# A change to a kernel

A Trainium2 kernel in raw Bass. Each change is traced through the code before it is run; then its result is given, and at the end why.

## The inputs

From the reference program:

~~~python
D_MODEL = 1024
BATCH = 1
SEQ = 1024
DEPTH = 1
DEC_BATCH = 1
DEC_SEQ = 64
PAST_LEN = 512
CHUNK = 64
D_MIX = D_MODEL
D_CONV = D_MIX // 4
D_ATT = D_MIX // 2
D_SC = D_MIX - D_CONV - D_ATT
N_HEADS_B = 8
HEAD_DIM_B = D_ATT // N_HEADS_B
CONV_A_WIDTH = 31
CONV_C_WIDTH = 3
BAND_CHUNKS = 8
BAND_PAST = BAND_CHUNKS * CHUNK
REL_CLIP = 128
N_REL = 2 * REL_CLIP + 1
N_MEM = 256
N_HEADS_X = 4
HEAD_DIM_X = D_MODEL // N_HEADS_X
D_FF = 4 * D_MODEL
EPS = 1e-6
NEG = -1e30
IN_COLS = 2 * D_CONV + 3 * D_ATT + 3 * D_SC
SPLITS = (D_CONV, 2 * D_CONV, 2 * D_CONV + D_ATT, 2 * D_CONV + 2 * D_ATT, 2 * D_CONV + 3 * D_ATT,
          2 * D_CONV + 3 * D_ATT + D_SC, 2 * D_CONV + 3 * D_ATT + 2 * D_SC)
kernel_name = 'hybrid_streaming_encoder_step'
~~~

The reference program's inputs, by name, type and shape:

~~~text
x_prompt: float32 [1, 1024, 1024]
x_sample: float32 [1, 64, 1024]
cache_conv_a: float32 [1, 1, 30, 256]
cache_band_k: float32 [1, 1, 512, 8, 64]
cache_band_v: float32 [1, 1, 512, 8, 64]
cache_conv_c: float32 [1, 1, 2, 256]
cache_mem_k: float32 [1, 1, 256, 4, 256]
cache_mem_v: float32 [1, 1, 256, 4, 256]
mem_prompt: float32 [1, 256, 1024]
norm_mix: float32 [1, 1024]
w_in: float32 [1, 1024, 2816]
conv_a_w: float32 [1, 31, 256]
conv_a_b: float32 [1, 256]
ln_a_g: float32 [1, 256]
ln_a_b: float32 [1, 256]
q_norm: float32 [1, 64]
k_norm: float32 [1, 64]
rel_bias: float32 [1, 8, 257]
conv_c_w: float32 [1, 3, 256]
out_norm: float32 [1, 1024]
w_out: float32 [1, 1024, 1024]
norm_x: float32 [1, 1024]
norm_mem: float32 [1, 1024]
w_xq: float32 [1, 1024, 1024]
w_xk: float32 [1, 1024, 1024]
w_xv: float32 [1, 1024, 1024]
xq_norm: float32 [1, 256]
xk_norm: float32 [1, 256]
w_xo: float32 [1, 1024, 1024]
norm_ff: float32 [1, 1024]
w_up: float32 [1, 1024, 4096]
w_down: float32 [1, 4096, 1024]
~~~

## The kernel

This version passes the check below. Parts that the changes do not touch are left out, as marked.

~~~python
from contextlib import ExitStack
import numpy as np
import concourse.bass as bass
from concourse import mybir
F32 = mybir.dt.float32
F32R = mybir.dt.float32r
ACT = mybir.ActivationFunctionType
ALU = mybir.AluOpType
AX = mybir.AxisListType
P = 128
D = 1024
KT = D // P
SEQ, DEC = 1024, 64
NCH = 3
CH = 364
T = NCH * CH
TOK = SEQ + DEC
NMEM = 256
# ... lines 19 to 22 left out
BLK = [128 * b for b in range(8)] + [T - 128]
BC = [(0, 384, (0, 1, 2)), (384, 768, (3, 4, 5)), (768, T, (6, 7, 8))]
_cols = {}
# ... lines 26 to 29 left out
    _cols[_name] = _n
    _n += _w
NPAR = _n
S_MEM, S_IN, S_OUT, S_XQ, S_XO, S_UP = 0, 16, 38, 46, 54, 62
# ... lines 34 to 53 left out
        self.tile_read = sem("tile_read")
        self.stat_done = sem("stat_done")
        self.stat_read = sem("stat_read")
        self.rc_done = sem("rc_done")
        self.bc_done = sem("bc_done")
        self.bc_used = sem("bc_used")
# ... lines 60 to 86 left out
        self.xa_nrm = sem("xa_nrm")
        self.ya_sig = sem("ya_sig")
        self.ya_done = sem("ya_done")
        self.gn_done = sem("gn_done")
# ... lines 91 to 100 left out
        self.cq_rc = sem("cq_rc")
        self.gq_ready = sem("gq_ready")
        self.rx_ready = sem("rx_ready")
# ... lines 104 to 118 left out
        self.pt_lo = sem("pt_lo")
        self.pv_done = sem("pv_done")
        self.o_used = sem("o_used")
# ... lines 122 to 125 left out
        self.b_lo = sem("b_lo")
# ... lines 127 to 133 left out
        self.xkv_lo = sem("xkv_lo")
# ... lines 135 to 159 left out
def build(nc, xT, memT, slabs, par, rbrev, ctxa, ctxc, kcT, vc, mkcT, mvc,
          o_y, o_ca, o_cc, o_k, o_v, o_kc, o_vc, o_mk, o_mv):
    ctx = ExitStack()
    with ctx:
        base = (nc.sbuf_base + 31) // 32 * 32
        TB = 4 * T
        A0, B0, Y0, W0 = base, base + 16 * TB, base + 32 * TB, base + 40 * TB
        R0 = W0 + 3 * 8192
        def at(name, shape, dt, off):
            return nc.alloc_sbuf_tensor_at(name, shape, dt, offset=off, align_bytes=16)
# ... lines 170 to 172 left out
        B = [at("B_hi", [P, KT * T], F32R, B0), at("B_lo", [P, KT * T], F32R, B0 + 8 * TB)]
# ... lines 174 to 181 left out
        ID = at("ident", [P, P], F32, c0)
        ONE = at("ones", [P, 2], F32, c0 + 512)
        SEL = at("half_sel", [P, 2], F32, c0 + 544)
        PAR = at("params", [P, NPAR], F32, c0 + 576)
# ... lines 186 to 189 left out
        CKC = at("ck_rstd", [P, 8], F32, c1 + 160)
        CQR = at("cq_root", [P, 8, 9, 2], F32, c1 + 192)
        CQC = at("cq_rstd", [P, 8, 9, 2], F32, c1 + 192 + 576)
        EPSC = at("eps", [P, 1], F32, c1 + 192 + 1152)
        GQ = at("gq_scaled", [P, 3], F32, c1 + 192 + 1184)
# ... lines 195 to 200 left out
        MSQ = at("mem_sq", [P, 8, NMEM], F32, B0 + 24576)
        KV = at("mem_kv", [P, 16, NMEM], F32, B0 + 32768)
        VMN = at("mem_v", [P, 2, D], F32, B0 + 49152)
        MSUM = at("mem_sum", [P, NMEM], F32, B0 + 57344)
        RM = at("mem_rstd", [P, NMEM], F32, B0 + 60416)
        RAWM = at("w_raw_mem", [P, 2, D], F32, B0 + 61440)
        def slot(name, i, dt=F32):
            return at(name, [P, T], dt, B0 + i * TB)
        UEW = CA + SEQ + CA + DEC
        UE = at("ua_ext", [P, 2, UEW], F32, B0)
        CAW = UEW - CA
# ... lines 212 to 218 stand in the diff
            o = A0 + 8 * r * TB
            AT.append(BandOperands(
                Q=[at(f"q_hi{r}", [P, T], F32R, o), at(f"q_lo{r}", [P, T], F32R, o + TB)],
                K=[at(f"k_hi{r}", [P, T], F32R, o + 2 * TB), at(f"k_lo{r}", [P, T], F32R, o + 3 * TB)],
# ... lines 223 to 227 left out
        SS = [at(f"scores{r}", [P, 2, 640], F32, B0 + 5120 * r) for r in range(2)]
        BIAS = [at("bias0", [P, 2, 640], F32, B0 + 10240), at("bias1", [P, 2, 640], F32, W0 + 18432)]
        PT = [[at(f"pt_{n}{r}", [P, 4, 256], F32R, W0 + 4096 * (2 * r + x)) for x, n in enumerate(("hi", "lo"))]
              for r in range(2)]
# ... lines 232 to 237 stand in the diff
        ext_d = nc.dram_tensor("bias_ext_d", [8, 768], F32, kind="Internal").ap()
# ... lines 239 to 242 left out
        W2 = [at("w_hi_b", [P, 2, D], F32R, A0 + 2 * TB + 8192), at("w_lo_b", [P, 2, D], F32R, A0 + 2 * TB + 16384)]
        XSQ = [at(f"xq_sq{i}", [P, T], F32, B0 + (6 + i) * TB) for i in range(2)]
        CX, XR = [], []
        for h, (q0, kv0) in enumerate(((B0 + 2 * TB, B0 + 10 * TB), (A0 + 8 * TB, A0 + 12 * TB), (A0, A0 + 4 * TB))):
            CX.append(CrossOperands(
                Q=[at(f"xq_hi{h}", [P, 2 * T], F32R, q0), at(f"xq_lo{h}", [P, 2 * T], F32R, q0 + 2 * TB)],
                KV=[at(f"xkv_hi{h}", [P, 4, 512], F32R, kv0), at(f"xkv_lo{h}", [P, 4, 512], F32R, kv0 + 8192)]))
            XR.append(at(f"xkv_raw{h}", [P, 4, 512], F32, kv0 + 8192))
        CX, XR = CX + CX[1:2], XR + XR[1:2]
        XPT = [at("xpt_hi", [P, 2, 512], F32R, W0 + 8192), at("xpt_lo", [P, 2, 512], F32R, W0 + 8192 + 4096)]
        XS = at("x_scores", [P, 2, 2, NMEM], F32, W0 + 16384)
        HID = TT
        def y(i):
            return Y[:, i * T:(i + 1) * T]
        Y4, Y5 = y(4), y(5)
        PS = ctx.enter_context(nc.psum_tensor("ps", [P, 8, 512], F32))
# ... lines 259 to 263 left out
        def par_col(name, i=0):
            return PAR[:, _cols[name] + i:_cols[name] + i + 1]
        def ps_tile(par):
            return PS[:, 3 * par:3 * par + 3, 0:CH]
        def chunks(ap):
# ... lines 269 to 287 left out
        def dve_split2(e, sl, par):
            e.wait_ge(s.w_hi, sl + 1)
            e.tensor_tensor(W2[1][:, par], RAW2[:, par], W2[0][:, par].bitcast(F32), ALU.subtract).then_inc(s.w_lo, 1)
        def cache_lo(e, j):
            r = AT[j % 2]
            for n, (dst, src) in enumerate(((r.KC, RKC[:, :]), (r.VC, RVC[:, :, :]))):
                e.wait_ge(s.kc_hi, 2 * j + n + 1)
                full = (slice(None),) * len(dst[0].shape)
                e.tensor_tensor(dst[1][full], src, dst[0][full].bitcast(F32), ALU.subtract).then_inc(s.kc_lo, 1)
# ... lines 297 to 311 left out
        def pe_part(e, par, wpar, X, ks, W=None, k0=0, woff=0, first=True, last=True, kwait=None):
            wh, wl = W or (WH, WL)
            for n, k in enumerate(ks):
                if kwait is not None:
                    kwait(k)
                w = slice(woff + k * P, woff + (k + 1) * P)
                for m, (wt, xt) in enumerate(((wh, X[0]), (wh, X[1]), (wl, X[0]))):
                    for c in range(NCH):
                        col = (k0 + k) * T + c * CH
                        ins = e.matmul(PS[:, 3 * par + c, 0:CH], wt[:, wpar, w], xt[:, col:col + CH],
                                       start=(first and n == 0 and m == 0), stop=(last and n == len(ks) - 1 and m == 2))
            if last:
                ins.then_inc(s.tile_done, 1)
# ... lines 325 to 332 left out
            def used(self, n):
                return n - self.other
        def pe_stat(e, cnt, pairs, rhs, bc_seen):
            if cnt.stat:
                e.wait_ge(s.stat_read, cnt.stat)
            if bc_seen:
                e.wait_ge(s.bc_used, bc_seen)
            for b, t0 in enumerate(BLK):
                for n, src in enumerate(pairs):
                    ins = e.matmul(PS[:, 6, 2 * b:2 * b + 2], src[:, t0:t0 + P], rhs[:, :],
                                   start=(n == 0), stop=(n == len(pairs) - 1))
            ins.then_inc(s.stat_done, 1)
            cnt.stat += 1
        def pe_bcast(e, cnt, src, first_wait=None, chunks=(0, 1, 2)):
            def used(n):
                e.wait_ge(s.bc_used, cnt.used(n))
            if first_wait is not None:
                first_wait()
            for c in chunks:
                lo, hi, blocks = BC[c]
                n = cnt.bc
                if c == 0:
                    used(n)
                if c == 1:
                    e.wait_ge(s.stat_read, cnt.stat)
                if c == 2:
                    used(n - 1)
                bank = 6 if c == 1 else 7
                for b in blocks:
                    ins = e.transpose(PS[:, bank, BLK[b] - lo:BLK[b] - lo + P], src(b), ID[:, :])
                ins.then_inc(s.bc_done, 1)
                cnt.bc += 1
        def act_bcast(e, cnt, dst):
            for c, (lo, hi, blocks) in enumerate(BC):
                bank = 6 if c == 1 else 7
                e.wait_ge(s.bc_done, cnt.bc + 1)
                e.activation(dst[:, lo:hi], PS[:, bank, 0:hi - lo], ACT.Copy).then_inc(s.bc_used, 1)
                cnt.bc += 1
        def act_root(e, cnt, dim):
            e.wait_ge(s.stat_done, cnt.stat + 1)
            if cnt.rc:
                e.wait_ge(s.rc_done, cnt.rc)
            e.activation(CRT[:, :], PS[:, 6, 0:18:2], ACT.Sqrt, bias=EPSC[:, :], scale=1.0 / dim)\
                .then_inc(s.stat_read, 1)
            cnt.stat += 1
            cnt.rc += 1
# ... lines 379 to 393 left out
        CUM = [0]
# ... lines 395 to 409 left out
        def xexps(u):
# ... lines 411 to 418 stand in the diff
            return g * 8 + (S_UP + (8 if not isinstance(g, int) or g < N_G - 1 else 4))
# ... lines 420 to 423 left out
        K_AC, K_O = (6, 7, 0, 1), (2, 3, 4, 5)
# ... lines 425 to 427 left out
        def _(sp):
# ... lines 429 to 479 left out
        def _(g):
# ... lines 481 to 525 left out
                g.dma_start(o_cc[1, i], y(i)[:, T - CC:T]).then_inc(s.state_out, 16)
            def load_bias(j):
# ... lines 528 to 534 stand in the diff
                    g.wait_ge(s.bias_in, 16 * j)
                g.dma_start(BIAS[j % 2][:, :, :], bass.AP(rep_d.tensor, 2 * j * 768 + 127,
# ... lines 537 to 540 left out
                g.memset(BIAS[j % 2][0:64, :, 576:640], BIG).then_inc(s.bias_ready, 1)
                g.wait_ge(s.bias_ready, 2 * j + 1)
# ... lines 543 to 549 stand in the diff
                g.dma_start(RKC[:, :], kcT[j]).then_inc(s.cache_in, 16)
                g.dma_start(RVC[:, :, :], vc[:, :, j * P:(j + 1) * P].rearrange("a p n -> p a n")).then_inc(s.cache_in, 16)
            g.wait_ge(s.tile_read, S_IN + 22)
# ... lines 553 to 596 left out
        def _(e):
# ... lines 598 to 651 left out
            for n in range(4):
                e.wait_ge(s.mv_tr, n + 1)
                e.activation(VMN[:, n // 2, (n % 2) * 512:(n % 2) * 512 + 512], PS[:, 6 + n % 2, :], ACT.Copy)\
# ... lines 655 to 658 left out
            def group_sq(n, tiles, ready, cnt_ready):
                e.wait_ge(ready, cnt_ready)
# ... lines 661 to 666 stand in the diff
                    group_sq(0, (y(6), y(7)), s.yc_done, 4)
                if i == 11:
                    act_root(e, cnt, 256)
                if i == 12:
                    act_bcast(e, cnt, BCC)
                if 11 <= i <= 18:
                    j = i - 11
                    e.wait_ge(s.tile_read, S_IN + 10 + j + 1)
                    e.wait_ge(s.stat_done, cnt.stat)
                    e.activation(TT[:, :], QKV[j][:, :], ACT.Square).then_inc(s.qk_sq, 1)
                    e.wait_ge(s.stat_done, cnt.stat + 1)
# ... lines 678 to 680 left out
                if i == 19:
                    e.wait_ge(s.stat_done, cnt.stat + 1)
                    e.activation(CRT[:, :], PS[:, 6, 0:18:2], ACT.Copy, scale=1.0 / 256).then_inc(s.stat_read, 1)
                    cnt.stat += 1
                    act_bcast(e, cnt, BCM)
                    group_sq(1, (y(0), y(1)), s.xa_sub, 2)
                if i == 20:
                    act_root(e, cnt, 256)
                    act_bcast(e, cnt, BCV)
                    for h in range(2):
                        e.wait_ge(s.xa_nrm, h + 1)
# ... lines 692 to 703 stand in the diff
                if j >= 2:
                    e.wait_ge(s.pv_done, 9 * (j - 1))
                e.activation(r.KC[0][:, :], RKC[:, :], ACT.Copy).then_inc(s.kc_hi, 1)
                e.activation(r.VC[0][:, :, :], RVC[:, :, :], ACT.Copy).then_inc(s.kc_hi, 1)
            def q_hi(j):
                e.wait_ge(s.q_nrm, 3 * j + 3)
                e.activation(AT[j % 2].Q[0][:, :], QKV[j][:, :], ACT.Copy).then_inc(s.qk2_hi, 1)
            def k_hi(j):
                e.wait_ge(s.k_nrm, 3 * j + 3)
                e.activation(AT[j % 2].K[0][:, :], QKV[4 + j][:, :], ACT.Copy).then_inc(s.qk2_hi, 1)
            def v_hi(j, c):
                r = AT[j % 2]
                e.wait_ge(s.bc_done, N_ACT_BC + 9 * j + 7 + c)
                bank = 6 if c == 1 else 7
                nb = 3 if c < 2 else 2
                e.activation(r.V[0][:, 3 * c:3 * c + nb], PS[:, bank, 0:nb * P].rearrange("p (b n) -> p b n", n=P),
                             ACT.Copy).then_inc(s.v_hi, 1)
                if c == 2:
                    e.activation(r.V[0][0:64, 8], PS[0:64, bank, 256:384], ACT.Copy).then_inc(s.v_hi, 1)
# ... lines 723 to 732 stand in the diff
                for x in CHUNKS.get(i, ()):
                    if x >= 6:
                        v_hi(j, x - 6)
            def exps(n):
                _, cols, _ = keys(n)
# ... lines 738 to 751 left out
            def pt_hi(n):
                for p in range(pieces(n)):
                    rows, w = piece(n, p)
                    e.wait_ge(s.t_done, CUM[n] + p + 1)
                    if n >= 2:
                        e.wait_ge(s.pv_done, n - 1)
                        e.wait_ge(s.pt_lo, CUM[n - 1])
                    e.activation(pt_piece(0, n, p), PS[0:rows, 4 + p, 0:w], ACT.Copy).then_inc(s.pt_hi, 1)
            def o_square(i):
                e.wait_ge(s.pad_ready, 9)
                e.wait_ge(s.o_used, 18 * (i + 1))
                if i >= 2:
                    e.wait_ge(s.o_sum, i - 1)
                e.activation(OS[min(i, 1)][:, :], y(2 + i), ACT.Square).then_inc(s.o_sq, 1)
# ... lines 766 to 777 stand in the diff
                pt_hi(n)
                if n + 1 < N_U:
# ... lines 780 to 785 stand in the diff
                    o_square(0)
# ... lines 787 to 793 left out
                if n in (32, 33):
                    act_split2(e, S_OUT + n - 32, n - 32)
# ... lines 796 to 867 left out
            def xpt_hi(q):
# ... lines 869 to 875 left out
                e.activation(XPT[0][:, :, 0:w], PS[:, k:k + 2, 0:w], ACT.Copy).then_inc(s.x_pthi, 1)
            def xo_hi(q):
                h, g = divmod(q, 3)
                e.wait_ge(s.x_pv, q + 1)
                for d in range(2):
# ... lines 881 to 887 stand in the diff
                if last:
# ... lines 889 to 894 stand in the diff
                for h, part in X_SPLIT.get(u, ()):
                    x_hi_part(h, part)
                if u in (17, 18):
                    act_split2(e, S_XO + u - 17, u - 17)
# ... lines 899 to 901 left out
            for par in range(2):
                act_split(e, S_XO + 2 + par, par, S_XO)
# ... lines 904 to 931 left out
        def _(e):
# ... lines 933 to 1051 left out
            def conv_c(i, gate, h3, out):
                for j in range(3):
                    w = par_col("conv_c_w", 2 * j + i)
                    src = y(i)[:, j:j + T - CC]
                    if j == 0:
# ... lines 1057 to 1059 left out
                        e.tensor_scalar(gate[:, 0:T - CC], src, w, None, ALU.mult).then_inc(s.c3_done, 1)
                    else:
                        e.wait_ge(s.c3_done, 3 * i + j)
                        e.scalar_tensor_tensor(gate[:, 0:T - CC], src, w, gate[:, 0:T - CC], ALU.mult, ALU.add)\
                            .then_inc(s.c3_done, 1)
            def group_sum(n):
                e.wait_ge(s.g_sq, 2 * n + 2)
# ... lines 1067 to 1072 stand in the diff
                    evac(i, y(4) if c == 0 else y(2))
                elif i in (5, 8):
# ... lines 1075 to 1077 left out
                    e.wait_ge(s.tile_read, S_IN + i + 1)
                    e.tensor_tensor(y(c)[:, CC:CC + SEQ], a[:, 0:SEQ], b[:, 0:SEQ], ALU.mult).then_inc(s.uc_done, 1)
                    e.tensor_tensor(y(c)[:, 2 * CC + SEQ:T], a[:, SEQ:TOK], b[:, SEQ:TOK], ALU.mult)\
# ... lines 1081 to 1105 left out
                        e.scalar_tensor_tensor(y(6 + c), y(6 + c), par_col("out_norm", 6 + c), BCC[:, :],
                                               ALU.mult, ALU.mult).then_inc(s.gn_done, 1)
# ... lines 1108 to 1117 left out
                if i == 20:
                    dve_recip(e, cnt)
                    cnt.bc += 3
                    for h in range(2):
                        e.wait_ge(s.bc_used, cnt.bc)
                        e.wait_ge(s.xa_sub, 2)
                        e.scalar_tensor_tensor(y(h), y(h), par_col("ln_a_g", h), BCV[:, :], ALU.mult, ALU.mult)\
                            .then_inc(s.xa_nrm, 1)
                    for h in range(2):
                        e.wait_ge(s.ya_sig, h + 1)
                        e.scalar_tensor_tensor(y(h), y(h), par_col("ln_a_b", h), SGM[h][:, :], ALU.add, ALU.mult)\
                            .then_inc(s.ya_done, 1)
# ... lines 1130 to 1141 stand in the diff
                e.scalar_tensor_tensor(dst[:, lo:hi], dst[:, lo:hi], gain, PS[:, 6 if c == 1 else 7, 0:hi - lo],
                                       ALU.mult, ALU.mult).then_inc(done, 1)
# ... lines 1144 to 1153 left out
            def prepare(j, i):
                for x in CHUNKS.get(i, ()):
                    if x < 3:
                        heads_nrm(QKV[j], GQ[:, 0:1], s.q_nrm, x)
                    elif x < 6:
                        heads_nrm(QKV[4 + j], par_col("k_norm"), s.k_nrm, x - 3)
                    else:
# ... lines 1161 to 1168 stand in the diff
                _, cols, off = keys(n)
# ... lines 1170 to 1172 left out
                if n >= 2:
                    e.wait_ge(s.t_done, CUM[n - 1])
# ... lines 1175 to 1180 left out
            def normalise(n):
                _, cols, _ = keys(n)
# ... lines 1183 to 1186 left out
                e.reciprocal(REC[:, m:m + 2], SUM[:, m:m + 2]).then_inc(s.rec_done, 1)
                e.wait_ge(s.rec_done, n + 1)
                for h in range(2):
                    e.tensor_scalar(SS[n % 2][:, h, 0:cols], SS[n % 2][:, h, 0:cols], REC[:, m + h:m + h + 1], None,
                                    ALU.mult).then_inc(s.p_ready, 1)
            def pt_lo(n):
                for p in range(pieces(n)):
                    rows, w = piece(n, p)
# ... lines 1195 to 1206 stand in the diff
                e.memset(y(i)[:, TOK:T], 0.0).then_inc(s.pad_ready, 1)
            e.wait_ge(s.gq_ready, 2)
# ... lines 1209 to 1212 left out
            def b_lo(n, k):
                e.wait_ge(s.b_hi, n + 1)
                sl = slice(k * T, (k + 1) * T)
                e.tensor_tensor(B[1][:, sl], y(k), B[0][:, sl].bitcast(F32), ALU.subtract).then_inc(s.b_lo, 1)
# ... lines 1217 to 1224 stand in the diff
                if n + 1 < N_U:
                    biased(n + 1)
# ... lines 1227 to 1234 stand in the diff
                    b_lo(0, 6)
                if n == 31:
                    b_lo(1, 7)
                if n == 32:
                    o_add(2)
                if n in (33, 34):
                    dve_split2(e, S_OUT + n - 33, n - 33)
# ... lines 1242 to 1250 stand in the diff
                if i < 3:
                    o_norm(i + 1)
                e.wait_ge(s.o_nrm, i + 1)
                b_lo(4 + i, 2 + i)
            for par in range(2):
                dve_split(e, S_OUT + 2 + par, par)
            e.wait_ge(s.o_nrm, 4)
            e.memset(ACC[:, :], 0.0).then_inc(s.acc_zero, 1)
            def residual(t0, i, par, norm, src_in, acc0, src0=0):
# ... lines 1260 to 1285 left out
            def xq_nrm(h, chunks):
                e.wait_ge(s.xs_sq, 2 * h + 2)
                for c in chunks:
                    lo, hi, _ = BC[c]
# ... lines 1290 to 1292 left out
                    for k in range(2):
                        ins = e.scalar_tensor_tensor(y(2 * h + k)[:, lo:hi], y(2 * h + k)[:, lo:hi],
# ... lines 1295 to 1347 left out
            def xo_lo(q):
                h, g = divmod(q, 3)
                for d in range(2):
                    lo, c, w = (512 * g, 0, 512) if g < 2 else (SEQ, 64, 64)
# ... lines 1352 to 1357 left out
            for u in range(N_XU):
# ... lines 1359 to 1362 left out
                q, last = xgroup(u)
# ... lines 1364 to 1367 left out
                done = q if last else None
# ... lines 1369 to 1371 left out
                if u == 8:
                    for X in B:
                        e.wait_ge(s.stat_done, N_STAT_X + 4)
                        e.wait_ge(s.xs_sum, 4)
# ... lines 1376 to 1383 stand in the diff
            e.wait_ge(s.tile_read, S_XO)
            e.memset(ACC[:, :], 0.0).then_inc(s.acc_zero, 1)
            e.wait_ge(s.acc_zero, 2)
            for par in range(2):
                residual(S_XO, 0, par, "norm_ff", s.y1_in, 16)
            with e.Fori(1, 4) as i:
                for par in range(2):
                    residual(S_XO, i, par, "norm_ff", s.y1_in, 16)
                    dve_split(e, i * 2 + (S_XO + 2 + par), par)
# ... lines 1393 to 1434 left out
        def _(e):
            cnt = Count()
            e.wait_ge(s.const_ready, 6)
            def mem_tile(par, first=False):
                for k in range(KT):
                    if first:
                        e.wait_ge(s.mem_lo, k + 1)
                    for m, (wt, xt) in enumerate(((WH, MX[0]), (WH, MX[1]), (WL, MX[0]))):
                        ins = e.matmul(PS[:, 3 * par, 0:NMEM], wt[:, par, k * P:(k + 1) * P],
# ... lines 1444 to 1449 left out
            for b in range(2):
                ins = e.matmul(PS[:, 6, 2 * b:2 * b + 2], MSUM[:, b * P:(b + 1) * P], ONE[:, :], start=True, stop=True)
# ... lines 1452 to 1469 left out
            def rc_wait(n):
                return lambda: e.wait_ge(s.rc_done, n)
            def crc(b):
# ... lines 1473 to 1479 left out
            for h in range(4):
                for b in range(2):
                    c = 2 * (2 * h + b)
                    for k in range(2):
                        ins = e.matmul(PS[:, 6, c:c + 2], MSQ[:, 2 * h + k, b * P:(b + 1) * P], ONE[:, :],
# ... lines 1485 to 1490 left out
            for h in range(4):
                for b in range(2):
                    c = 2 * h + b
                    ins = e.transpose(PS[:, 6 + h // 2, (c % 4) * P:(c % 4 + 1) * P],
# ... lines 1495 to 1498 left out
            for n in range(4):
# ... lines 1500 to 1503 left out
                for f in range(4):
                    ins = e.transpose(PS[:, 6 + n % 2, f * P:(f + 1) * P],
                                      KV[:, 8 + 4 * (n % 2) + f, (n // 2) * P:(n // 2 + 1) * P], ID[:, :])
                ins.then_inc(s.mv_tr, 1)
            n_rc = 1
            for i in range(3, 22):
# ... lines 1510 to 1522 left out
                if i == 19:
                    e.wait_ge(s.conv_step, 64)
                    pe_stat(e, cnt, (y(0), y(1)), ONE, cnt.bc)
                    st = cnt.stat
                    pe_bcast(e, cnt, lambda b: CRT[:, b:b + 1].to_broadcast([P, P]), lambda: e.wait_ge(s.stat_read, st))
                if i == 20:
                    e.wait_ge(s.g_sum, 2)
                    pe_stat(e, cnt, (TT[:, :],), ONE, cnt.bc)
                    n_rc += 1
                    pe_bcast(e, cnt, crc, rc_wait(n_rc))
                if i == 21:
# ... lines 1534 to 1548 stand in the diff
                        w = P if b < 8 else 64
                        ins = e.transpose(PS[0:w, 6 if c == 1 else 7, (b % 3) * P:(b % 3 + 1) * P],
                                          QKV[8 + j][:, b * P:b * P + w], ID[:, :])
                ins.then_inc(s.bc_done, 1)
                cnt.bc += 1
            def scores(n):
                j, b = divmod(n, 9)
                r = AT[j % 2]
# ... lines 1557 to 1562 stand in the diff
                q0 = P * b if b < 8 else TOK - P
                if b < 8:
# ... lines 1565 to 1568 left out
                for K, k0, w, bank in parts:
                    for m, (qx, kx) in enumerate(((0, 0), (1, 0), (0, 1))):
                        for h in range(2):
                            rows = slice(64 * h, 64 * h + 64)
                            ins = e.matmul(PS[:, 2 * h + bank, 0:w], r.Q[qx][rows, q0:q0 + P], K[kx][rows, k0:k0 + w],
                                           start=(m == 0), stop=(m == 2))
                ins.then_inc(s.s_done, 1)
            def transposes(n):
                tiles, cols, _ = keys(n)
# ... lines 1578 to 1580 left out
                for kt in range(tiles):
# ... lines 1582 to 1584 left out
                    for h in range(2):
                        ins = e.transpose(PS[0:w, 4 + kt // 2, (kt % 2) * 256 + h * P:(kt % 2) * 256 + h * P + P],
# ... lines 1587 to 1589 left out
            def values(n):
                j, b = divmod(n, 9)
                r = AT[j % 2]
                tiles, cols, _ = keys(n)
# ... lines 1594 to 1597 left out
                for kt in range(tiles):
# ... lines 1599 to 1601 left out
                    for m, (vx, px) in enumerate(((0, 0), (0, 1), (1, 0))):
# ... lines 1603 to 1607 left out
                        ins = e.matmul(PS[:, 7, 0:256], lhs, rhs,
                                       start=(kt == 0 and m == 0), stop=(kt == tiles - 1 and m == 2))
                ins.then_inc(s.pv_done, 1)
            def used(n):
                k = n - N_ACT_BC
                if k <= 0:
                    e.wait_ge(s.bc_used, n)
                    return
                j, k = divmod(k, 9)
                if k == 0:
                    j, k = j - 1, 9
                if k <= 3:
                    e.wait_ge(s.q_nrm, 3 * j + k)
                elif k <= 6:
                    e.wait_ge(s.k_nrm, 3 * j + k - 3)
# ... lines 1623 to 1635 stand in the diff
                    values(n - 1)
                if n + 2 < N_U:
                    scores(n + 2)
                for x in CHUNKS.get(n % 9, ()) if n < 27 else ():
                    if x % 3 == 1:
                        e.wait_ge(s.pt_lo, CUM[n + 1])
# ... lines 1642 to 1662 stand in the diff
                    e.wait_ge(s.tile_read, i * 2 + (S_OUT + par - 1))
                    pe_tile(e, par, par, B)
            def xq_tile(i):
                e.wait_ge(s.w_lo, S_XQ + i + 1)
                e.wait_ge(s.tile_read, S_XQ + i - 1)
# ... lines 1668 to 1674 stand in the diff
            assert cnt.stat == N_STAT_X, cnt.stat
            n_rc += 1
            pe_bcast(e, cnt, crc, rc_wait(n_rc))
            xq_tile(1)
            for h in range(3):
                xq_tile(2 * h + 2)
                if h:
                    pe_bcast(e, cnt, crc, chunks=(2,))
                xq_stat(h)
                xq_tile(2 * h + 3)
                n_rc += 1
                pe_bcast(e, cnt, crc, rc_wait(n_rc), chunks=(0, 1))
            def xscores(u):
                h, p = divmod(u, 5)
                r = CX[h]
# ... lines 1690 to 1695 stand in the diff
                for b in range(xblocks(u)):
                    q0 = P * (2 * p + b) if p < 4 else TOK - P
                    for n, (k, qx, kx) in enumerate((k, qx, kx) for k in range(2) for qx, kx in ((0, 0), (1, 0), (0, 1))):
                        ins = e.matmul(PS[:, u % 2, b * NMEM:(b + 1) * NMEM], r.Q[qx][:, k * T + q0:k * T + q0 + P],
                                       r.KV[kx][:, kk, k * NMEM:(k + 1) * NMEM], start=(n == 0), stop=(n == 5))
                ins.then_inc(s.x_s, 1)
            def xtransposes(u):
                q, _ = xgroup(u)
# ... lines 1704 to 1706 left out
                for b in range(xblocks(u)):
                    c = (u % 5 % 2) * 2 + b if u % 5 < 4 else 0
                    for k in range(2):
                        ins = e.transpose(PS[:, 2 + 2 * (q % 2) + k, c * P:(c + 1) * P],
                                          XS[:, u % 2, b, k * P:(k + 1) * P], ID[:, :])
                ins.then_inc(s.x_t, 1)
            def xvalues(q):
# ... lines 1714 to 1720 left out
                if q < 2:
                    e.wait_ge(s.bc_used, cnt.used(cnt.bc))
                    e.wait_ge(s.stat_read, cnt.stat)
                for d in range(2):
                    for n, (k, vx, px) in enumerate((k, vx, px) for k in range(2) for vx, px in ((0, 0), (0, 1), (1, 0))):
                        v0 = k * NMEM + d * P
                        ins = e.matmul(PS[:, 6 + d, 0:w], r.KV[vx][:, vv, v0:v0 + P], XPT[px][:, k, 0:w],
                                       start=(n == 0), stop=(n == 5))
                ins.then_inc(s.x_pv, 1)
            e.wait_ge(s.tile_read, S_XO - 1)
            xscores(0)
# ... lines 1732 to 1738 stand in the diff
                if u + 2 < N_XU:
# ... lines 1740 to 1745 stand in the diff
                    pe_bcast(e, cnt, crc, rc_wait(n_rc))
                q, last = xgroup(u)
                done = q if last else None
# ... lines 1749 to 1848 left out
~~~

## The check

Each version is built for the chip and then run in the instruction-level simulator with its race detector on. The run must end, and the outputs must be finite and agree with the reference within bounds. A version can fail by a data race, a semaphore race, a deadlock, NaN or inf, wrong values, a read of memory that it has not written, or a refusal by the build. The simulator fills memory that was never written with NaN and refuses most reads of bytes that still belong to an earlier tile.

## Change 1, to the kernel above

~~~diff
--- before.py
+++ after.py
@@ -212,7 +212,7 @@
         CAV = at("conv_acc", [P, 2, CAW], F32, B0 + 9216)
         QKV = [slot(f"q_raw{j}", 12 + j) for j in range(4)] + [slot(f"k_raw{j}", 8 + j) for j in range(4)] \
             + [slot(f"v_raw{j}", 7 - j) for j in range(4)]
-        BCC, BCM, BCV, BCN = slot("bc_c", 6), slot("bc_mean", 4), slot("bc_var", 0), slot("bc_a", 1)
+        BCC, BCM, BCV = slot("bc_c", 6), slot("bc_mean", 4), slot("bc_var", 0)
         SGM = [slot("sig0", 2), slot("sig1", 3)]
         AT = []
         for r in range(2):
@@ -232,6 +232,7 @@
         PT5 = [[at("pt5_hi0", [P, 256], F32R, W0 + 16384), at("pt5_lo0", [P, 256], F32R, W0 + 17408)],
                [at("pt5_hi1", [P, 256], F32R, W0 + 23552), at("pt5_lo1", [P, 256], F32R, B0 + 15360)]]
         RX = at("rstd_heads", [P, 9, 2, 64], F32, R0)
+        RX0 = at("rstd_heads_q0", [P, 9, 2, 64], F32, B0 + 4128)
         RKC = at("kc_raw", [P, 512], F32, R0 + 4608)
         RVC = at("vc_raw", [P, 4, P], F32, R0 + 6656)
         BX = at("bias_ext", [8, 768], F32, B0 + 5 * TB)
@@ -411,8 +412,8 @@
             return 9 * (u // 5) + 2 * (u % 5)
         def xgroup(u):
             return 3 * (u // 5) + (u % 5) // 2, u % 5 in (1, 3, 4)
-        X_SPLIT = {0: ((1, 0), (1, 1)), 1: ((1, 2),), 2: ((1, 3),), 5: ((2, 0), (2, 1)), 6: ((2, 2),), 7: ((2, 3),),
-                   10: ((3, 0),), 11: ((3, 1), (3, 2)), 12: ((3, 3),)}
+        X_SPLIT = {0: ((1, 0), (1, 1)), 1: ((1, 2),), 2: ((1, 3),), 3: ((2, 0),), 4: ((2, 1),), 5: ((2, 2),), 6: ((2, 3),),
+                   10: ((3, 0), (3, 1)), 11: ((3, 2),), 12: ((3, 3),)}
         def su(g):
             return g * 8 + (S_UP + 4)
         def sd(g):
@@ -528,7 +529,7 @@
                 if j >= 2:
                     g.wait_ge(s.ttr_done, 18 * (j - 1))
                 else:
-                    g.wait_ge(s.gn_done, 4)
+                    g.wait_ge(s.ya_done, 2)
                     g.wait_ge(s.w_lo, S_OUT)
                     g.wait_ge(s.tile_done, S_OUT)
                 if j >= 1:
@@ -543,7 +544,6 @@
                 g.memset(BIAS[j % 2][64:128, :, 0:64], BIG).then_inc(s.bias_ready, 1)
             def load_cache(j):
                 if j == 0:
-                    g.wait_ge(s.gn_done, 4)
                     g.wait_ge(s.stat_done, 14)
                 else:
                     g.wait_ge(s.kc_lo, 2 * j)
@@ -661,6 +661,18 @@
                 e.wait_ge(s.stat_done, cnt.stat)
                 e.activation(TT[:, :], tiles[0], ACT.Square).then_inc(s.g_sq, 1)
                 e.activation(Y4, tiles[1], ACT.Square).then_inc(s.g_sq, 1)
+            def rstd_heads(j, which):
+                if j == 0 and which == 0:
+                    e.wait_ge(s.cq_rc, 1)
+                    e.wait_ge(s.xa_nrm, 2)
+                elif j == 0:
+                    e.wait_ge(s.stat_done, 14)
+                    e.wait_ge(s.tile_read, S_OUT)
+                else:
+                    e.wait_ge(s.bc_done, N_ACT_BC + 9 * j + 3 * which)
+                e.activation((RX0 if j == which == 0 else RX)[:, :, :, :],
+                             CQC[:, j + 4 * which].unsqueeze(3).to_broadcast([P, 9, 2, 64]), ACT.Copy)\
+                    .then_inc(s.rx_ready, 1)
             for i in range(4, 22):
                 win_split(i)
                 if i == 10:
@@ -692,12 +704,8 @@
                         e.activation(SGM[h][:, :], y(h), ACT.Sigmoid, bias=par_col("ln_a_b", h)).then_inc(s.ya_sig, 1)
                     group_sq(2, (y(0), y(1)), s.ya_done, 2)
                 if i == 21:
+                    rstd_heads(0, 0)
                     act_root(e, cnt, 256)
-                    act_bcast(e, cnt, BCN)
-            def rstd_heads(j, which):
-                e.wait_ge(s.bc_done, N_ACT_BC + 9 * j + 3 * which)
-                e.activation(RX[:, :, :, :], CQC[:, j + 4 * which].unsqueeze(3).to_broadcast([P, 9, 2, 64]), ACT.Copy)\
-                    .then_inc(s.rx_ready, 1)
             def cache_hi(j):
                 r = AT[j % 2]
                 e.wait_ge(s.cache_in, 32 * (j + 1))
@@ -723,10 +731,11 @@
             def prepare(j, i):
                 if i == 0:
                     rstd_heads(j, 0)
-                if i == 1:
+                if i == 2 and j:
                     cache_hi(j)
                 if i == 3:
-                    rstd_heads(j, 1)
+                    if j:
+                        rstd_heads(j, 1)
                     q_hi(j)
                 if i == 5:
                     k_hi(j)
@@ -766,12 +775,12 @@
             def b_hi(k):
                 e.wait_ge(s.kv_out, 128)
                 e.wait_ge(s.v_lo, 16)
+                e.wait_ge(s.bc_used, N_ACT_BC + 3)
                 e.activation(B[0][:, k * T:(k + 1) * T], y(k), ACT.Copy).then_inc(s.b_hi, 1)
             N_ACT_BC = cnt.bc
-            cnt.bc += 36
-            e.wait_ge(s.cq_rc, 1)
-            e.wait_ge(s.gn_done, 4)
-            for i in range(7):
+            cnt.bc += 39
+            rstd_heads(0, 1)
+            for i in range(1, 7):
                 prepare(0, i)
             exps(0)
             for n in range(N_U):
@@ -780,6 +789,8 @@
                     exps(n + 1)
                 if n:
                     o_out(n - 1)
+                if n == 0:
+                    cache_hi(0)
                 if n < 27:
                     prepare(n // 9 + 1, n % 9)
                 if n == 28:
@@ -881,7 +892,6 @@
                     lo, c, w = (512 * g, 0, 512) if g < 2 else (SEQ, 64, 64)
                     col = (2 * h + d) * T + lo
                     e.activation(B[0][:, col:col + w], PS[:, 6 + d, c:c + w], ACT.Copy).then_inc(s.x_ohi, 1)
-            act_root(e, cnt, 256)
             done = None
             for u in range(N_XU):
                 q, last = xgroup(u)
@@ -889,6 +899,8 @@
                     xpt_hi(q)
                 if u + 2 < N_XU:
                     xexp(u + 2)
+                if u == 1:
+                    act_root(e, cnt, 256)
                 if done is not None:
                     xo_hi(done)
                 done = q if last else None
@@ -1067,6 +1079,13 @@
                 e.tensor_tensor(TT[:, :], TT[:, :], Y4, ALU.add).then_inc(s.g_sum, 1)
             for i in range(4, 22):
                 win_split(i)
+                if i == 21:
+                    e.wait_ge(s.stat_read, 13)
+                    e.reciprocal(CQC[:, :, :, :].rearrange("p j b e -> p (j b e)"),
+                                 CQR[:, :, :, :].rearrange("p j b e -> p (j b e)")).then_inc(s.cq_rc, 1)
+                    e.tensor_scalar(GQ[:, 0:1], par_col("q_norm"), -0.125, None, ALU.mult).then_inc(s.gq_ready, 1)
+                    e.tensor_scalar(GQ[:, 1:3], PAR[:, _cols["xq_norm"]:_cols["xq_norm"] + 2], -0.0625, None, ALU.mult)\
+                        .then_inc(s.gq_ready, 1)
                 if i in (4, 7):
                     c = (i - 4) // 3
                     e.wait_ge(s.ue_done, 4)
@@ -1130,12 +1149,6 @@
                     group_sum(2)
                 if i == 21:
                     dve_recip(e, cnt)
-                    cnt.bc += 3
-                    for h in range(2):
-                        e.wait_ge(s.bc_used, cnt.bc)
-                        e.wait_ge(s.ya_done, 2)
-                        e.scalar_tensor_tensor(y(h), y(h), par_col("out_norm", h), BCN[:, :], ALU.mult, ALU.mult)\
-                            .then_inc(s.gn_done, 1)
             def heads_nrm(dst, gain, done, c):
                 lo, hi, _ = BC[c]
                 e.wait_ge(s.bc_done, cnt.bc + 1)
@@ -1161,8 +1174,6 @@
                         v_lo(j, x - 6)
                     cnt.bc += 1
                 if j == 0:
-                    if i == 2:
-                        cache_lo(e, j)
                     if i in (4, 6):
                         qk_lo(e, j, (i - 4) // 2)
             def biased(n):
@@ -1195,12 +1206,6 @@
                     e.wait_ge(s.pt_hi, CUM[n] + p + 1)
                     e.tensor_tensor(pt_piece(1, n, p), PS[0:rows, 4 + p, 0:w], pt_piece(0, n, p).bitcast(F32),
                                     ALU.subtract).then_inc(s.pt_lo, 1)
-            e.wait_ge(s.stat_read, 13)
-            e.reciprocal(CQC[:, :, :, :].rearrange("p j b e -> p (j b e)"),
-                         CQR[:, :, :, :].rearrange("p j b e -> p (j b e)")).then_inc(s.cq_rc, 1)
-            e.tensor_scalar(GQ[:, 0:1], par_col("q_norm"), -0.125, None, ALU.mult).then_inc(s.gq_ready, 1)
-            e.tensor_scalar(GQ[:, 1:3], PAR[:, _cols["xq_norm"]:_cols["xq_norm"] + 2], -0.0625, None, ALU.mult)\
-                .then_inc(s.gq_ready, 1)
             e.wait_ge(s.g_sum, 3)
             e.wait_ge(s.stat_done, 14)
             for i in range(2, 6):
@@ -1217,8 +1222,18 @@
             def o_norm(i):
                 e.scalar_tensor_tensor(y(2 + i), y(2 + i), par_col("out_norm", 2 + i), RSTD[:, :],
                                        ALU.mult, ALU.mult).then_inc(s.o_nrm, 1)
+            def ya_norm(chunks):
+                for c in chunks:
+                    lo, hi, _ = BC[c]
+                    e.wait_ge(s.bc_done, cnt.bc + 1)
+                    for h in range(2):
+                        ins = e.scalar_tensor_tensor(y(h)[:, lo:hi], y(h)[:, lo:hi], par_col("out_norm", h),
+                                                     PS[:, 6 if c == 1 else 7, 0:hi - lo], ALU.mult, ALU.mult)
+                    ins.then_inc(s.bc_used, 1)
+                    cnt.bc += 1
             for i in range(7):
                 prepare(0, i)
+            e.wait_ge(s.ya_done, 2)
             biased(0)
             normalise(0)
             for n in range(N_U):
@@ -1227,8 +1242,14 @@
                 pt_lo(n)
                 if n + 1 < N_U:
                     normalise(n + 1)
+                if n == 1:
+                    cache_lo(e, 0)
                 if n < 27:
                     prepare(n // 9 + 1, n % 9)
+                if n == 27:
+                    ya_norm((0, 1))
+                if n == 28:
+                    ya_norm((2,))
                 if n == 29:
                     o_add(1)
                 if n == 30:
@@ -1242,9 +1263,9 @@
             b_lo(2, 0)
             b_lo(3, 1)
             o_add(3)
+            cnt.other = 36
             dve_recip(e, cnt)
             cnt.bc += 3
-            cnt.other = 36
             e.wait_ge(s.bc_used, cnt.used(cnt.bc))
             o_norm(0)
             for i in range(4):
@@ -1376,8 +1397,8 @@
                         e.wait_ge(s.x_pv, 3)
                         e.memset(X[:, :].bitcast(F32).rearrange("p (k t) -> p k t", t=T)[:, :, TOK:T], 0.0)\
                             .then_inc(s.o_pad, 1)
-                if u in (17, 18):
-                    dve_split2(e, S_XO + u - 17, u - 17)
+                if u in (18, 19):
+                    dve_split2(e, S_XO + u - 18, u - 18)
             xo_lo(done)
             for par in range(2):
                 dve_split(e, S_XO + 2 + par, par)
@@ -1534,15 +1555,17 @@
                     e.wait_ge(s.g_sum, 3)
                     pe_stat(e, cnt, (TT[:, :],), ONE, cnt.bc)
                     n_rc += 1
-                    pe_bcast(e, cnt, crc, rc_wait(n_rc))
             def prepare(j, x):
                 which, c = divmod(x, 3)
                 used(cnt.bc - (0, 2, 1)[c])
+                if j == 0 and x == 1:
+                    e.wait_ge(s.stat_read, cnt.stat)
                 if which < 2:
                     e.wait_ge(s.rx_ready, 2 * j + which + 1)
                     for b in BC[c][2]:
                         t0 = BLK[b] - BC[c][0]
-                        ins = e.transpose(PS[:, 6 if c == 1 else 7, t0:t0 + P], RX[:, b].rearrange("p e d -> p (e d)"),
+                        rx = RX0 if j == which == 0 else RX
+                        ins = e.transpose(PS[:, 6 if c == 1 else 7, t0:t0 + P], rx[:, b].rearrange("p e d -> p (e d)"),
                                           ID[:, :])
                 else:
                     for b in range(3 * c, 3 * c + 3):
@@ -1557,6 +1580,7 @@
                 tiles, cols, _ = keys(n)
                 if b == 0:
                     e.wait_ge(s.qk2_lo, 2 * j + 2)
+                if b == 8:
                     e.wait_ge(s.kc_lo, 2 * j + 2)
                 if n:
                     e.wait_ge(s.ttr_done, 2 * n)
@@ -1623,13 +1647,15 @@
                 else:
                     e.wait_ge(s.v_lo, 4 * j + k - 6 + (k == 9))
             N_ACT_BC = cnt.bc
-            e.wait_ge(s.tile_read, S_OUT)
             for x in range(9):
                 prepare(0, x)
+            e.wait_ge(s.tile_read, S_OUT)
             scores(0)
             scores(1)
             for n in range(N_U):
                 transposes(n)
+                if n in (28, 29):
+                    e.wait_ge(s.bc_used, cnt.used(cnt.bc))
                 if n and n - 1 < 27 and (n - 1) % 9 in CHUNKS:
                     used(cnt.bc)
                 if n:
@@ -1642,21 +1668,28 @@
                     else:
                         e.wait_ge(s.o_used, 2 * n)
                     prepare(n // 9 + 1, x)
+                if n in (27, 28):
+                    cnt.other = 36
+                    e.wait_ge(s.o_used, 2 * n)
+                    e.wait_ge(s.pt_lo, CUM[n + 1])
+                    pe_bcast(e, cnt, crc, rc_wait(n_rc), chunks=(0, 1) if n == 27 else (2,))
             values(N_U - 1)
-            def out_part(i, ks, first, base):
+            order = K_AC + K_O
+            def out_part(i, ks):
                 e.wait_ge(s.w_lo, S_OUT + i + 1)
-                pe_part(e, i, i, B, ks, W=W2, first=first, last=not first,
-                        kwait=lambda k: e.wait_ge(s.b_lo, base + ks.index(k) + 1))
-            out_part(0, K_AC, True, 0)
+                pe_part(e, i, i, B, ks, W=W2, first=ks[0] == order[0], last=ks[-1] == order[-1],
+                        kwait=lambda k: e.wait_ge(s.b_lo, order.index(k) + 1))
+            out_part(0, K_AC)
             e.wait_ge(s.o_sum, 3)
             pe_stat(e, cnt, (OS[0][:, :],), ONE, 0)
             n_rc += 1
-            out_part(1, K_AC, True, 0)
+            out_part(1, K_AC[0:2])
             e.wait_ge(s.o_used, 2 * N_U)
-            cnt.other = 36
             pe_bcast(e, cnt, crc, rc_wait(n_rc))
-            out_part(0, K_O, False, 4)
-            out_part(1, K_O, False, 4)
+            out_part(1, K_AC[2:4])
+            for k in K_O:
+                out_part(0, (k,))
+                out_part(1, (k,))
             with e.Fori(1, 4) as i:
                 for par in range(2):
                     e.wait_ge(s.w_lo, i * 2 + (S_OUT + par + 1))
@@ -1668,7 +1701,7 @@
                 pe_tile(e, i % 2, i % 2, A, kwait=(lambda k: e.wait_ge(s.a_lo, 9 + k)) if i == 0 else None)
             def xq_stat(h):
                 e.wait_ge(s.xs_sum, h + 1)
-                pe_stat(e, cnt, (XSQ[0][:, :],), ONE, cnt.used(cnt.bc))
+                pe_stat(e, cnt, (XSQ[0][:, :],), ONE, cnt.used(cnt.bc - 1))
             xq_tile(0)
             e.wait_ge(s.acc_done, 16)
             pe_stat(e, cnt, (ACC[:, :],), ONE, cnt.used(cnt.bc))
@@ -1690,6 +1723,8 @@
                 kk = 0 if p < 4 else 2
                 if p == 0:
                     e.wait_ge(s.xq_lo, 2 * h + 2)
+                    e.wait_ge(s.xkv_lo, 2 * h + 1)
+                if p == 4:
                     e.wait_ge(s.xkv_lo, 2 * h + 2)
                 if u >= 2:
                     e.wait_ge(s.x_exp, xexps(u - 1))
@@ -1732,7 +1767,6 @@
             xscores(1)
             e.wait_ge(s.tile_read, S_XO)
             pe_bcast(e, cnt, crc, chunks=(2,))
-            xq_stat(3)
             done = None
             for u in range(N_XU):
                 xtransposes(u)
@@ -1740,6 +1774,8 @@
                     xscores(u + 2)
                 if done is not None:
                     xvalues(done)
+                if u == 0:
+                    xq_stat(3)
                 if u == 3:
                     e.wait_ge(s.x_olo, 2)
                     n_rc += 1
~~~

### Trace

1. Hunks in order.
- BCN (slot 1) is dropped. RX0 is added at B0+4128.
- X_SPLIT is rescheduled for heads 2 and 3.
- `load_bias` waits `ya_done` 2 in place of `gn_done` 4. `load_cache(0)` loses its `gn_done` wait.
- ACT: `rstd_heads` moves ahead and the BCN broadcast goes. `cache_hi(0)` moves to n == 0, other heads to i == 2. `b_hi` waits `bc_used` N_ACT_BC+3, and `cnt.bc += 39`. The last `act_root(e, cnt, 256)` moves to u == 1.
- DVE: the CQC/GQ work moves into i == 21. The BCN multiply goes and `ya_norm` comes at n = 27 and 28. `cache_lo(0)` moves to n == 1. `cnt.other` is set earlier, and the late `dve_split2` calls move to u = 18, 19.
- PE: the i == 21 broadcast goes. `prepare(0, x)` comes before the `tile_read` wait. The `kc_lo` wait moves to b == 8. Ya broadcasts come at n = 27, 28. `out_part` is regrouped. `xq_stat` waits for one broadcast fewer. The `xkv_lo` wait is split, and `xq_stat(3)` moves to u == 0.

2. RX0 bytes. TB = 4·1092 = 4368. RX0 takes 9·2·64·4 = 4608 bytes, so B0+4128 to B0+8736. That is the last 240 bytes of BCV plus all of the old BCN slot, and it ends where SGM[0] starts. Could it overwrite BCV too early? ACT waits `xa_nrm` 2, and both BCV reads end there. SS[0] (B0 to B0+5120) overlays RX0, but DVE reaches `biased(0)` only after `heads_nrm` waited on `bc_done` for all three RX0 chunks. SS[1] reaches into SGM[0], and `e.wait_ge(s.ya_done, 2)` covers that. ACT writes all of RX0 before `rx_ready` 1, and PE waits for it.

3. BIAS[0] lies at B0+10240 to B0+15360, inside slots 2 and 3, which are the sigmoids. Their last readers increment `ya_done`, so `ya_done` 2 suffices. `load_cache(0)` keeps `stat_done` 14. Stats are 2 for memory, 1 on ACC, 1 at i = 11, 8 for q/k, then i = 19, 20, 21, so the 14th is PE's read of TT at i = 20.

4. Can the early CQC reciprocal deadlock? DVE at i = 21 waits `stat_read` 13, which ACT gives at i = 19. ACT then waits `cq_rc` 1 before the `act_root` at i = 21. DVE's later `dve_recip` follows the reciprocal, so no cycle forms.

5. First PE chunks, with N = N_ACT_BC (three lower in ACT and PE alike, and DVE drops its `+= 3`). x = 0 waits `bc_used` N. x = 1 waits N-1 and, newly, `stat_read` 14, so bank 6 is free of `act_root` (rather `cnt.stat`, which is 15 here, the count that the `act_root` at i = 21 gives). x = 2 waits `q_nrm` 1. x = 3 needs `rx_ready` 2, which ACT gives only after `tile_read` S_OUT, and the v transposes at x = 6 come later still. RX is rewritten for j = 1 after `bc_done` N+9.

6. Cache. ACT `cache_hi(0)` at n = 0 raises `kc_hi` to 2. DVE `cache_lo(0)` at n = 1 raises `kc_lo` to 2. PE needs it for `scores(8)`, issued at n = 6. `load_cache(1)` waits `kc_lo` 2, and ACT wants its data at n = 2. DVE at n = 1 needs only ACT's exponentials of unit 2, issued at ACT n = 1. It closes, and head 2 waits `pv_done` 9 before overwriting the shared cache operands. The lines that give the keys of b < 8 are partly left out. The moved wait fits a cache used only by the decode block.

7. Ya broadcast at n = 27. `cnt.bc` = N+36 and other = 36, so chunk 0 waits `bc_used` N, `o_used` 54 (bank 7 drained of unit 26) and `pt_lo` CUM[28] (bank 6 drained). ACT gives `o_used` 54 by `o_out(26)` at its n = 27. DVE runs `pt_lo(27)` before `ya_norm((0, 1))`. Is bank 6 overwritten by `transposes(28)`, which precedes the new `bc_used` wait? Bank 6 needs `kt // 2` = 2, hence five key tiles. Units 28 and 29 are b = 1 and 2 of head 3, with two and three tiles on the band geometry, so they touch banks 4 and 5. Bank 7 is guarded: before `values(27)` PE waits N+2, before `values(28)` N+3. Chunk 2 waits N+1, which is chunk 0 consumed.

8. `bc_used` now takes increments from ACT, then DVE, then ACT. DVE's three follow PE's wait for N. ACT's next need `bc_done` N+40, and PE issues that chunk after waiting N+3. Each wait can be met in one way only. `b_hi` waits N+3, so y(0) and y(1) are normalised before they are copied. DVE waited `ya_done` 2 before rescaling y in place. No printed line still needs `gn_done` 4.

9. The moved `cnt.other = 36` before `dve_recip`: the body of `dve_recip` is left out. With other at 0 a `bc_used` wait on `cnt.bc` could not have been met in the passing code, since the 36 head chunks do not increment it. The new value only lowers any such wait.

10. `out_part`. Order is 6, 7, 0, 1, 2, 3, 4, 5, matching `b_lo` 1 to 8. `first` holds for (6, 7, 0, 1) and (6, 7), `last` only for (5,). The two open groups use banks 0-2 and 3-5, so no start flag clears the other's bits, which the Trainium skill (PSUM) ties to one bank and quadrant. `tile_done` still rises for tile 0, then tile 1.

11. `xq_stat` writes bank 6. The last chunk broadcast is always c = 2 (bank 7), so `cnt.bc - 1` covers chunk 1 in bank 6. For h = 0, 1, 2 and 3 the preceding broadcast ends with chunk 2. `xvalues(0)` at u = 2 waits the full count and `stat_read` before reusing banks 6 and 7.

12. `xkv_lo`: p < 4 reads KV index 0 (kk), so the first half is enough. p = 4 reads index 2 and waits 2h+2. Head 2's operands lie at A0, apart from heads 0 and 1, so earlier splits hit no live head. Head 3 reuses CX[1]. `xscores(9)` goes out at PE u = 7, before ACT u = 10. The guards inside `x_hi_part` are left out.

13. Last `act_root(e, cnt, 256)` at ACT u = 1, after `xpt_hi(0)` and `xexp(3)`. It needs PE's `xq_stat(3)` at u = 0, which is earlier than the transposes `xpt_hi(0)` waits for. Could DVE's matching `dve_recip` stand before the normalisation of unit 1? Then DVE would wait for ACT, ACT for `x_t`, and PE for DVE. The lines placing that call are left out. PE wants its result only at u = 3, so a later position is possible. This stays undecided.

14. Forecast: bytes, banks and counts agree in every printed place. The riskiest new access is chunk 1 of ya in bank 6 beside the transposes, closed by the `pt_lo` CUM[n + 1] wait and the small tile counts of units 28 and 29. The remaining doubt is a hang around the moved `act_root`, and no printed line shows it. A pass is forecast.

Verdict before the run: it passes the check (chance of passing: 70 in 100).

### Result

The version passed the check.

## Why change 1 passed

A near version failed with a data race:

~~~text
PsumBankConflict: PSUM bank conflict (core 0): Activation READ(ps) and the earlier PE WRITE(ps) both use PSUM bank 6, partitions 0-31, and nothing orders them: the earlier instruction is PE instruction #2180 and engine Activation is only synchronized with PE instructions through #2174.
Prior Instruction I-6729 :  PE Matmult out=[dt.float32@ps_set+3328:[[4096, 128], [1, 128]]] in=[dt.float32@ident_59_set:[[128, 128], [1, 128]], dt.float32@rstd_heads_q0_135_set+640:[[1152, 128], [1, 128]]] start_tensor_calc=True stop_tensor_calc=True is_transpose=True tile_size=(128, 128) tile_position=(0, 0)  update:S[bc_done]++1
[cut]
~~~

From that version to this one (the hunks that bear on the fault; 12 others are left out):

~~~diff
--- before.py
+++ after.py
@@ -1556,4 +1559,6 @@
                 which, c = divmod(x, 3)
                 used(cnt.bc - (0, 2, 1)[c])
+                if j == 0 and x == 1:
+                    e.wait_ge(s.stat_read, cnt.stat)
                 if which < 2:
                     e.wait_ge(s.rx_ready, 2 * j + which + 1)
~~~

The easiest place to break is bank 6 just after the fifteenth statistic. `pe_stat` writes it, and ACT's `act_root` reads it with `PS[:, 6, 0:18:2]`. At `i == 21` ACT now issues `rstd_heads(0, 0)` before that `act_root`, so `rx_ready` 1 does not show that the read has ended. PE now reaches `prepare(0, 1)`, which transposes RX0 into bank 6, with only `bc_used` N-1 and `rx_ready` behind it.

The added `if j == 0 and x == 1: e.wait_ge(s.stat_read, cnt.stat)` waits for count 15, which that `act_root` itself gives. Chunk 0 and chunk 2 use bank 7.

The near version lacks this wait. Its message names a PE transpose of `rstd_heads_q0` at PS element 3328, which is bank 6 column 256, with source offset 640, which is block 5, the last of chunk 1. ACT was synchronized through PE #2174, likely the last matmul of the statistic. The six transposes of chunks 0 and 1 then run to #2180. The ACT reader is likely `act_root`; the message does not print it.

The rule comes from the message: two engines on one bank and partition quadrant must be ordered. The Trainium skill (PSUM) says the same of the chip, even at other columns. No chip run was made.

The trace in hindsight. The forecast was right. Step 5 decided it, with "waits N-1 and, newly, `stat_read` 14, so bank 6 is free of `act_root`", though the count that frees it is 15. Step 14 then ranked the ya chunk in bank 6 as riskiest, while the near run failed at the RX0 chunk.

Step 6 is false in "needs only ACT's exponentials of unit 2". DVE at n = 1 also waits `pt_hi` for `pt_lo(1)` and `kc_hi` 1 and 2 for `cache_lo(0)`. ACT issues those at its n = 0 and n = 1, so its conclusion stands.

The result settles the doubt of step 13 in the simulator: the moved `act_root` does not hang. Steps 6, 7, 9, 12 and 13 rested partly on left-out lines: the keys and tile counts, `o_out`, `dve_recip`, the guards in `x_hi_part`, and the placing of DVE's call.

To carry over. When PE writes are moved up behind a statistic in the same PSUM bank, check that PE is ordered after the instruction that reads the statistic, for example by a wait on its increment or on that of a later compute instruction of that engine, since an increment issued earlier on the reader's queue does not cover it.
